# A change to a kernel

A Trainium2 kernel in raw Bass. Each change is traced through the code before it is run; then its result is given, and at the end why.

## The inputs

From the reference program:

~~~python
D_MODEL = 1024
BATCH = 1
SEQ = 256
DEPTH = 2
HEAD_DIM = 64
MOBA_HEADS = 8
DSA_HEADS = 8
MOBA_BLOCK = 256
MOBA_TOPK = 3
MOBA_QCHUNK = 32
DSA_TOPK = 256
DSA_QBLOCK = 128
IDX_HEADS = 4
IDX_DIM = 64
REL_BUCKETS = 32
REL_MAX_DIST = 1024
MLA_HEADS = 16
MLA_Q_RANK = 384
MLA_KV_RANK = 256
MLA_NOPE = 64
MLA_ROPE = 32
MLA_V = 64
MLA_QK = MLA_NOPE + MLA_ROPE
MLA_QBLOCK = 128
ROPE_BASE = 10000.0
D_FF_DENSE = 2816
N_EXPERTS = 8
TOP_K = 2
D_FF_EXPERT = 3584
EPS = 1e-6
EVEN_IN_SIZES = [MOBA_HEADS * HEAD_DIM] * 3 + [DSA_HEADS * HEAD_DIM] * 3 + [IDX_HEADS * IDX_DIM, IDX_DIM, IDX_HEADS]
D_IN_EVEN = sum(EVEN_IN_SIZES)
ODD_IN_SIZES = [MLA_Q_RANK, MLA_KV_RANK, MLA_ROPE]
D_IN_ODD = sum(ODD_IN_SIZES)
kernel_name = "hybrid_moba_dsa_mla_moe"
_drawn_inputs = setup_inputs
def setup_inputs(seed: int = 0) -> dict:
    key = jax.random.key(seed)
    ks = iter(jax.random.split(key, 40))
    f32 = jnp.float32
    def w(shape, fan_in):
        return jax.random.normal(next(ks), shape, f32) * (fan_in ** -0.5)
    def gain(shape):
        return 1.0 + 0.1 * jax.random.normal(next(ks), shape, f32)
    NE = (DEPTH + 1) // 2
    NO = DEPTH // 2
    return {
        "x": jax.random.normal(next(ks), (BATCH, SEQ, D_MODEL), f32),
        "rel_bias": 0.5 * jax.random.normal(next(ks), (REL_BUCKETS, MOBA_HEADS + DSA_HEADS), f32),
        "mix_norm_e": gain((NE, D_MODEL)),
        "w_in_e": w((NE, D_MODEL, D_IN_EVEN), D_MODEL),
        "moba_q_norm": gain((NE, HEAD_DIM)),
        "moba_k_norm": gain((NE, HEAD_DIM)),
        "dsa_q_norm": gain((NE, HEAD_DIM)),
        "dsa_k_norm": gain((NE, HEAD_DIM)),
        "w_out_e": w((NE, (MOBA_HEADS + DSA_HEADS) * HEAD_DIM, D_MODEL), (MOBA_HEADS + DSA_HEADS) * HEAD_DIM),
        "ffn_norm_e": gain((NE, D_MODEL)),
        "w_gate_e": w((NE, D_MODEL, D_FF_DENSE), D_MODEL),
        "w_up_e": w((NE, D_MODEL, D_FF_DENSE), D_MODEL),
        "w_down_e": w((NE, D_FF_DENSE, D_MODEL), D_FF_DENSE),
        "mix_norm_o": gain((NO, D_MODEL)),
        "w_in_o": w((NO, D_MODEL, D_IN_ODD), D_MODEL),
        "q_a_norm": gain((NO, MLA_Q_RANK)),
        "kv_a_norm": gain((NO, MLA_KV_RANK)),
        "w_uq": w((NO, MLA_Q_RANK, MLA_HEADS * MLA_QK), MLA_Q_RANK),
        "w_ukv": w((NO, MLA_KV_RANK, MLA_HEADS * (MLA_NOPE + MLA_V)), MLA_KV_RANK),
        "mla_q_norm": gain((NO, MLA_QK)),
        "mla_k_norm": gain((NO, MLA_QK)),
        "w_out_o": w((NO, MLA_HEADS * MLA_V, D_MODEL), MLA_HEADS * MLA_V),
        "ffn_norm_o": gain((NO, D_MODEL)),
        "w_router": w((NO, D_MODEL, N_EXPERTS), D_MODEL),
        "b_router": 0.01 * jax.random.normal(next(ks), (NO, N_EXPERTS), f32),
        "w_gate_o": w((NO, N_EXPERTS, D_MODEL, D_FF_EXPERT), D_MODEL),
        "w_up_o": w((NO, N_EXPERTS, D_MODEL, D_FF_EXPERT), D_MODEL),
        "w_down_o": w((NO, N_EXPERTS, D_FF_EXPERT, D_MODEL), D_FF_EXPERT),
    }
def setup_inputs(seed=0):
    import zlib
    import numpy as np
    out = dict(_drawn_inputs(seed))
    spreads = {}
    factors = {}
    for name, (base, spread) in spreads.items():
        noise = np.random.default_rng([zlib.crc32(name.encode()), seed]).standard_normal(out[name].shape)
        drawn = base * np.exp(spread * noise) if base else spread * noise
        out[name] = __import__('jax').numpy.asarray(drawn.astype(out[name].dtype))
    for name, factor in factors.items():
        out[name] = (out[name] * factor).astype(out[name].dtype)
    return out
~~~

## The kernel

This version passes the check below. Parts that the changes do not touch are left out, as marked.

~~~python
import concourse.bass as bass
from concourse import mybir
from contextlib import ExitStack
P = 128
S = 256
TT = S // P
D = 1024
DC = D // P
HD = 64
NH = 16
IDXH = 4
BUCKETS = 32
FFD = 2816
QR, KVR, ROPE = 384, 256, 32
QKD = 96
NE = 8
FFE = 3584
# ... lines 18 to 21 left out
K_ID, K_IOTA, K_TRI, K_ONES = 0, 128, 256, 384
# ... lines 23 to 26 left out
LOG = 384
# ... lines 28 to 31 left out
NT = 512
G_MIX_E, G_FFN_E, G_MIX_O, G_FFN_O, G_QA, G_KVA, G_HEAD, G_MLA, G_ROWS = 0, 8, 16, 24, 32, 35, 37, 41, 43
IDXW = IDXH * HD + HD + IDXH
FF_TILES = -(-FFD // NT)
FE_TILES = FFE // NT
HALF = P // 2
PAIRS = NE // 2
EW = FFE
PAIR_CHUNKS = 48
PHASES = ((False, "g"), (False, "u"), (True, "g"), (True, "u"), (False, "d"), (True, "d"))
SG, SU, DOWN, SMALL_DOWNS = 16, 24, 32, 40
E_PLACES = 11
Q = P // 4
QW = EW // 4
QB = QW // P
L_TILES, S_TILES = 3, 2
# ... lines 48 to 53 stand in the diff
SPARE_PICK_AT = 16
GROUPS = 4
LG0 = 5
GH = NH // GROUPS
def hybrid_trunk(nc, x, rel_bias, mix_norm_e, w_in_e, moba_q_norm, moba_k_norm, dsa_q_norm,
# ... lines 59 to 63 left out
    def rows(w, r0, k, c0, n):
        return w[0][r0:r0 + k * P, c0:c0 + n].rearrange("(k p) n -> p k n", p=P)
    chunks = []
    def plan(aps):
        first = len(chunks)
        chunks.extend(aps)
        return first
    IN_TILES = [(6 * NT, IDXW)] + [(n * NT, NT) for n in range(6)]
    IN_TURN = [0, 1, 2, None, 3, 4, None]
    C_IN = plan([rows(w_in_e, kh * 512, 4, c, n) for c, n in IN_TILES for kh in range(2)])
    C_OUTE = plan([rows(w_out_e, kh * 512, 4, n * NT, NT) for kh in range(2) for n in range(2)])
    FF_W = [min(NT, FFD - j * NT) for j in range(FF_TILES)]
    C_FF = plan([rows((w_gate_e, w_up_e)[u], kh * 512, 4, j * NT, FF_W[j]) for j in range(FF_TILES)
# ... lines 77 to 84 left out
    C_MOE = len(chunks)
    with ExitStack() as ctx:
        sems = {}
        def sem(name):
            if name not in sems:
                sems[name] = ctx.enter_context(nc.semaphore(name))
            return sems[name]
# ... lines 92 to 99 left out
        X = sb("X", [P, TT, D])
        a_hi = sb("a_hi", [P, DC, S], f32r)
        a_hi_at = nc.sbuf_base - 4 * DC * S
# ... lines 103 to 115 left out
        iota = cst[:, K_IOTA:K_IOTA + P]
# ... lines 117 to 120 left out
        def place(at, name, shape, dt=f32):
            n = 1
            for v in shape[1:]:
                n *= v
            assert at + n <= arena_words, (name, at + n)
            return nc.alloc_sbuf_tensor_at(name, shape, dt, offset=base + 4 * at), at + n
        xn, z = place(0, "xn", [P, TT, D])
        v0, _ = place(0, "v0", [P, TT, NH * HD])
# ... lines 129 to 133 left out
        grow, _ = place(z1 - 512, "grow", [G_ROWS, P])
        lg, z2 = place(z1, "lg", [P, 4, LOG])
        pT, _ = place(z2, "pT", [P, 2, LOG])
# ... lines 137 to 145 left out
        lg_last, _ = place(z2, "lg_last", [P, LOG])
        brow, z1 = place(z1, "brow", [16, LOG])
        bias_in, z1 = place(z1, "bias_in", [BUCKETS + 1, LOG + 16])
        z0 = TT * D
# ... lines 150 to 152 left out
        hn, z = place(z, "hn", [P, 2, TT, NT])
        v1, _ = place(0, "v1", [P, TT, NH * 64])
        latn, z = place(z0, "latn", [P, TT, QR + KVR])
        rot, _ = place(z0, "rot", [P, 2, TT * GH * ROPE])
        latT, z = place(z, "latT", [P, 5, S])
        lg1, z1 = place(z0, "lg1", [P, 4, LOG])
# ... lines 159 to 163 left out
        kpj, _ = place(z, "kpj", [P, TT * ROPE])
# ... lines 165 to 168 left out
        EB = FFE // P - DC
        e_hi0, z = place(z0, "e_hi", [P, EB, P], f32r)
        e_lo0, z = place(z, "e_lo", [P, EB, P], f32r)
        y_hi, z = place(z, "y_hi", [P, D], f32r)
        y_lo, z = place(z, "y_lo", [P, D], f32r)
        sge, z = place(z, "sge", [P, 4, NT])
        backT, z = place(z, "backT", [P, S], f32r)
# ... lines 176 to 193 stand in the diff
        PS = ctx.enter_context(nc.psum_tensor("PS", [P, 8, NT], f32))
        bias_dram = nc.dram_tensor("bias_scratch", [16, LOG], f32)
        raw_full = [sem(f"raw_full{i}") for i in range(RAW)]
        ex_full = [sem(f"ex_full{i}") for i in range(E_PLACES)]
        hi_done, lo_done, mm_done = sem("hi_done"), sem("lo_done"), sem("mm_done")
# ... lines 199 to 207 left out
        for c in range(C_MOE):
# ... lines 209 to 213 left out
        def spanned(i):
            return [s for s in range(RAW + STG) if s * CW < (i + 1) * EW and (s + 1) * CW > i * EW]
        FREED = {n: max(freed[s] for s in spanned(i)) for n, i in ((0, 0), (1, 4), (4, 1), (5, 5), (6, 2), (7, 6), (8, 7), (9, 3))}
        def place_of(n):
            return RING[n % E_PLACES]
        def landed(n):
            return ex_full[n % E_PLACES], 16 * (n // E_PLACES + 1)
        def before(n):
            m = n - E_PLACES
# ... lines 223 to 233 stand in the diff
        def e_block(f, low=False):
            if f < EB:
                return (e_lo0 if low else e_hi0)[:, f, :]
            return (a_lo if low else a_hi)[:, f - EB, P:2 * P]
        def e_four(t_tile, b, low=False):
# ... lines 239 to 242 left out
        def turned_blocks(e, T, j):
            f0, n = 16 * T, E_BLOCKS[T]
            return e[:, f0:f0 + 4 * n, j * Q:(j + 1) * Q].rearrange("p (g b) i -> p b g i", b=n)
        def turned_bank(bank, T):
            n = E_BLOCKS[T]
            return PS[:, bank, 0:n * P].rearrange("p (b g i) -> p b g i", b=n, i=Q)
# ... lines 249 to 272 left out
        NQ = NT // 2
        LAST_QUARTERS, ROUTE_BANK = (2, 0), 4
        LAST_TURN = ((7, 0), (3, 0))
        block = ctx.enter_context(nc.Block())
        @block.sync
        def _(sp):
            for c, src in enumerate(chunks):
                if c < 2:
                    cols = slice(c * NT, (c + 1) * NT)
                    sp.dma_start(X[:, :, cols], x[0].rearrange("(t p) d -> p t d", p=P)[:, :, cols])\
                        .then_inc(sem(f"x_in{c}"), 16)
                if c == 2:
                    sp.dma_start(cst[:, P:K_ALL], consts[:, P:K_ALL]).then_inc(sem("cst_in"), 16)
                    sp.dma_start(bias_in[:, 0:LOG], buckets).then_inc(sem("buckets_in"), 16)
                    sp.dma_start(bias_in[0:BUCKETS, LOG:LOG + 16], rel_bias).then_inc(sem("buckets_in"), 16)
                if c >= RAW:
                    sp.wait_ge(mm_done, c - RAW + 1)
# ... lines 290 to 292 left out
            def expert_chunk(p, k, e):
                n = p * PAIR_CHUNKS + k
                at = k % 8
                if n >= E_PLACES:
                    sp.wait_ge(mm_done, C_MOE + before(n) + 1)
                if k >= DOWN:
                    rows_g = w_down_o[0][bass.ds(e, 1), at // 2 * QW:(at // 2 + 1) * QW, :]
# ... lines 300 to 304 left out
                if n == LAST:
                    sp.dma_start(dst[:, :, 0:LAST_AT], src[:, :, 0:LAST_AT]).then_inc(landed(n)[0], 16)
                    sp.dma_start(dst[:, :, LAST_AT:EW], src[:, :, LAST_AT:EW]).then_inc(sem("last_full"), 16)
                else:
                    sp.dma_start(dst, src).then_inc(landed(n)[0], 16)
# ... lines 310 to 314 left out
            for n in range(E_PLACES - 1):
                if n == 2:
                    sp.wait_ge(sem("at_olo"), NH)
                if n in FREED:
                    sp.wait_ge(mm_done, FREED[n])
                expert_chunk(0, n, 0)
            sp.wait_ge(sem("hn_set"), 3)
            sp.wait_ge(mm_done, C_ROUTE + 1)
            for n in range(E_PLACES - 1, SG):
                expert_chunk(0, n, 0)
            sp.wait_ge(sem("order_set"), 1)
# ... lines 326 to 328 left out
            def spare_chunk(i, k, e):
                slot = k % RAW
                sp.wait_ge(mm_done, M_SPARE + k - RAW + 1 + i * SPARE_CHUNKS)
# ... lines 332 to 334 left out
                elif k < SPARE_DOWN:
                    w = (w_gate_o, w_up_o)[k // 2 % 2]
                    src = w[0][bass.ds(e, 1), (k % 2) * 512:(k % 2) * 512 + 512, FFE - NT:FFE]
# ... lines 338 to 344 left out
                sp.dma_start(raw[:, slot, :].rearrange("p (k n) -> p k n", k=src.shape[1]), src)\
                    .then_inc(raw_full[slot], 16)
            sp.wait_ge(sem("need_set"), 1)
            most = sp.value_load(need[0:1, SPARES:SPARES + 1], min_val=-S, max_val=S)
            with sp.If(most > 0):
                sp.wait_ge(sem("moe_add"), 8 * PAIRS)
                with sp.Fori(0, SPARES) as e:
                    tokens = sp.value_load(need[0:1, bass.ds(e, 1)], min_val=-S, max_val=S)
                    with sp.If(tokens > 0):
                        expert = sp.value_load(order[0:1, bass.ds(e, 1)], min_val=0, max_val=NE - 1)
                        for k in range(SPARE_CHUNKS):
                            spare_chunk(e, k, expert)
                    with sp.Else():
                        sp.wait_ge(mm_done, M_SPARE + e * SPARE_CHUNKS)
# ... lines 359 to 368 stand in the diff
            nsplit = [0]
            def split(c):
                assert nsplit[0] == c
                nsplit[0] += 1
# ... lines 373 to 378 left out
                nc.scalar.activation(w_r[:, hi_slot(c), 0:n], raw[:, c % RAW, 0:n], ACT.Copy).then_inc(hi_done, 1)
# ... lines 380 to 382 left out
            def norm_evac(q, half):
                for c in (2 * half, 2 * half + 1):
                    act.wait_ge(sem("norm_t"), 4 * q + c + 1)
                    for d in range(2):
                        dc = 2 * c + d
                        nc.scalar.activation(a_hi[:, dc, :], PS[:, 4 + c, d * S:(d + 1) * S], ACT.Copy,
                                             scale=gain[:, 8 * q + dc:8 * q + dc + 1]).then_inc(sem("norm_hi"), 1)
            def norm_squares(q, half):
# ... lines 391 to 394 left out
                cols = slice(half * NT, (half + 1) * NT)
# ... lines 396 to 403 left out
            def pair_step(s):
# ... lines 405 to 409 left out
                if 2 <= s < NH // 2 + 2:
                    for h in (2 * s - 4, 2 * s - 3):
# ... lines 412 to 414 left out
                        nc.scalar.activation(pT[:, h % 2, :], PS[:, 6, 0:LOG], ACT.Copy).then_inc(sem("at_pt"), 1)
# ... lines 416 to 605 left out
            def group_evac(g, half):
                for h in range(GH * g + 2 * half, GH * g + 2 * half + 2):
                    act.wait_ge(sem("grp_tr"), h + 1)
                    for s, col in enumerate((G_ROWS + 4, G_MLA + 1)):
                        nc.scalar.activation(qkT[0:QKD, h, s * S:(s + 1) * S], PS[0:QKD, turn_group_bank(h), s * S:(s + 1) * S],
                                             ACT.Copy, scale=gain[0:QKD, col:col + 1]).then_inc(sem("grp_ev"), 1)
            for g in range(GROUPS):
# ... lines 613 to 624 left out
                nc.scalar.activation(v1[:, :, g * GH * 64:(g + 1) * GH * 64].rearrange("p t (h n) -> p t h n", h=GH),
                                     kv[:, :, :, 64:128], ACT.Copy).then_inc(sem("v_read"), 1)
# ... lines 627 to 638 left out
            def turned(c, n):
                act.wait_ge(sem("norm_t"), 12 + c + 1)
                nc.scalar.activation(xT[:, 2 * c:2 * c + n, :], PS[:, 4 + c, 0:n * S].rearrange("p (d t) -> p d t", d=n),
                                     ACT.Copy).then_inc(sem("xt_act"), 1)
            def quarter_squares(q, t):
                act.wait_ge(sem("resid"), 6 + q)
                cols = slice(NT + q * NQ, NT + (q + 1) * NQ)
                dst = nst[:, 3, 2 + t:3 + t] if q else st[:, 2 + t:3 + t]
                nc.scalar.activation(junk[:, t, 0:NQ], X[:, t, cols], ACT.Square, accum_out=dst).then_inc(sem("norm_ss"), 1)
            def gathered_first():
                act.wait_ge(sem("moe_gath"), 1)
                nc.scalar.activation(xe[:, 0:4, 0:L_CAP], PS[:, FIRST_GATHER[0], 0:4 * L_CAP].rearrange("p (d t) -> p d t", d=4), ACT.Copy)\
                    .then_inc(sem("x_act"), 1)
            def gathered_small():
                act.wait_ge(sem("moe_gath"), 3)
                nc.scalar.activation(xe[:, :, L_CAP:X_CAP], PS[:, GATHER_S0, :].rearrange("p (d t) -> p d t", d=DC), ACT.Copy)\
                    .then_inc(sem("x_act"), 1)
            def gathered(p):
                for i in (0, 2):
                    act.wait_ge(sem("moe_gath"), 3 * p + i + 1)
                    a, b = GATHERED[i]
                    nc.scalar.activation(xe[:, a:b, :], PS[:, GATHER[i], 0:(b - a) * X_CAP].rearrange("p (d t) -> p d t", d=b - a),
                                         ACT.Copy).then_inc(sem("x_act"), 1)
            def large_silu(p, j):
                act.wait_ge(mm_done, C_MOE + p * PAIR_CHUNKS + 8)
                nc.scalar.activation(e_l[:, j, :], two_banks(LARGE_GATE[j]), ACT.Silu).then_inc(sem("l_silu"), 1)
            def large_turned(p, j):
                act.wait_ge(sem("l_tr"), 3 * p + j + 1)
                nc.scalar.activation(e_l[:, j, :], two_banks(LARGE_UP[j]), ACT.Copy).then_inc(sem("l_ev"), 1)
            def small_silu(p, j):
                act.wait_ge(mm_done, C_MOE + p * PAIR_CHUNKS + SU)
                nc.scalar.activation(e_s[:, j, :], two_banks(SMALL_GATE[j]), ACT.Silu).then_inc(sem("s_silu"), 1)
            def small_turned(p, j):
                act.wait_ge(sem("s_tr"), 2 * p + j + 1)
# ... lines 673 to 683 stand in the diff
                for j in range(L_TILES):
                    large_silu(p, j)
                for j in range(L_TILES):
                    large_turned(p, j)
                for j in range(S_TILES):
                    small_silu(p, j)
                for j in range(S_TILES):
# ... lines 691 to 694 left out
                small_result(p)
            def spare(i):
                for k in range(SPARE_CHUNKS):
                    act.wait_ge(raw_full[k % RAW], F_SPARE[k % RAW] + 16 * (k // RAW + 1) + i * (16 * SPARE_CHUNKS // RAW))
                    act.wait_ge(mm_done, M_SPARE + k - STG + 1 + i * SPARE_CHUNKS)
                    nc.scalar.activation(w_r[:, RAW + k % STG, :], raw[:, k % RAW, :], ACT.Copy).then_inc(hi_done, 1)
                    if k == 3:
                        for h in range(2):
                            act.wait_ge(sem("spare_gath"), 2 * i + h + 1)
                            nc.scalar.activation(a_hi[:, 4 * h:4 * h + 4, 0:P],
                                                 PS[:, 4 + h, :].rearrange("p (d t) -> p d t", d=4), ACT.Copy)\
# ... lines 706 to 738 left out
            with act.If(most > 0):
                act.wait_ge(sem("moe_add"), 8 * PAIRS)
# ... lines 741 to 752 left out
        def _(dve):
# ... lines 754 to 777 left out
            def first_gain():
                dve.wait_ge(sem("gain0_tr"), 1)
                nc.vector.tensor_copy(gain[:, 0:DC], PS[:, 0, 0:DC]).then_inc(sem("gain0_copy"), 1)
            def gains():
                dve.wait_ge(sem("gain_tr"), 1)
                nc.vector.tensor_copy(gain[:, DC:G_ROWS], PS[:, 2, DC:G_ROWS]).then_inc(sem("gain_copy"), 1)
# ... lines 784 to 1092 left out
            def group_squares(g):
                dve.wait_ge(sem("grp_sq"), 2 * g + 1)
                nc.vector.tensor_reduce(st[:, 80:80 + TH], sq1[:, 0:TT * QR].rearrange("p (a n) -> p a n", n=QKD),
                                        AX.X, ALU.add).then_inc(sem("grp_sqread"), 1)
                dve.wait_ge(sem("grp_sq"), 2 * g + 2)
                nc.vector.tensor_reduce(st[:, 80 + TH:96],
                                        sq1[:, TT * QR:TT * QR + TH * 64].rearrange("p (a n) -> p a n", n=64),
                                        AX.X, ALU.add).then_inc(sem("grp_sqread"), 1)
# ... lines 1101 to 1110 left out
            def group_queries(g):
# ... lines 1112 to 1117 left out
                nc.vector.tensor_tensor(group_rows(g)[0], PS[:, qb:qb + 2, 0:GH * QKD].rearrange("p t (h n) -> p t h n", h=GH),
                                        rq.unsqueeze(3).to_broadcast([P, TT, GH, QKD]), ALU.mult).then_inc(sem("item_read"), 1)
            def group_keys(g):
# ... lines 1121 to 1124 left out
                nc.vector.tensor_tensor(k4[:, :, :, 0:64], kv[:, :, :, 0:64],
                                        rk.unsqueeze(3).to_broadcast([P, TT, GH, 64]), ALU.mult).then_inc(sem("item_read"), 1)
# ... lines 1127 to 1148 left out
            def gained(c0, n, first):
                cols = slice(c0, c0 + n)
                dve.wait_ge(sem("resid"), first)
                nc.vector.tensor_tensor(xn[:, :, cols], X[:, :, cols], ffg[:, cols].unsqueeze(1).to_broadcast([P, TT, n]),
                                        ALU.mult).then_inc(sem("hn_set"), 1)
            def last_residual(q):
                cols = slice(NT + q * NQ, NT + (q + 1) * NQ)
# ... lines 1156 to 1223 left out
            def by_size():
# ... lines 1225 to 1245 left out
                nc.vector.tensor_copy(order[:, NE:SPARES], row(4)[0:1, 0:PAIRS]).then_inc(sem("order_set"), 1)
# ... lines 1247 to 1262 left out
            def gates():
                dve.wait_ge(sem("top_exp"), 1)
                step(nc.vector.tensor_tensor(R(4), R(4), R(6), ALU.mult))
                step(nc.vector.tensor_reduce(st[:, 42:44], R(4), AX.X, ALU.add))
                step(nc.vector.reciprocal(st[:, 40:42], st[:, 42:44]))
                step(nc.vector.tensor_tensor(R(4), R(4), st[:, 40:42].unsqueeze(2).to_broadcast([P, TT, NE]), ALU.mult))
            def picks(i, n):
                for t in range(TT):
                    ins = nc.vector.tensor_scalar(pick[:, t, :], iota[:, :], pos[:, t, bass.ds(i, 1)],
                                                  nst[:, 3, 10 + t:11 + t], ALU.is_equal, ALU.mult)
                ins.then_inc(sem(n), 1)
            def gather_picks(p, large, small):
                for t in range(TT):
                    if large:
                        ins = nc.vector.tensor_scalar(xpick[:, t, 0:L_CAP], iota[:, 0:L_CAP], pos[:, t, p:p + 1],
                                                      nst[:, 3, 10 + t:11 + t], ALU.is_equal, ALU.mult)
                    if small:
                        ins = nc.vector.tensor_scalar(xpick[:, t, L_CAP:X_CAP], iota[:, 0:S_CAP], pos[:, t, p + PAIRS:p + PAIRS + 1],
                                                      nst[:, 3, 10 + t:11 + t], ALU.is_equal, ALU.mult)
                ins.then_inc(sem("moe_pick"), 1)
            def gated_picks(dst, e, c, n, done):
                slots = [P, P // n, n]
                for t in range(TT):
                    ins = nc.vector.tensor_scalar(dst[:, t, :].rearrange("p (a s) -> p a s", s=n),
                                                  iota[:, 0:n].unsqueeze(1).to_broadcast(slots), pos[:, t, bass.ds(e, 1)],
# ... lines 1288 to 1298 stand in the diff
                dve.wait_ge(sem("moe_gath"), 2)
                nc.vector.tensor_copy(xe[:, 4:8, 0:L_CAP], PS[:, FIRST_GATHER[1], 0:4 * L_CAP].rearrange("p (d t) -> p d t", d=4))\
                    .then_inc(sem("x_dve"), 1)
            def gathered(p):
                dve.wait_ge(sem("moe_gath"), 3 * p + 2)
# ... lines 1304 to 1319 stand in the diff
                nc.vector.tensor_tensor(e_l[:, j, :], two_banks(LARGE_UP[j]), e_l[:, j, :], ALU.mult).then_inc(sem("l_mul"), 1)
            def small_mul(p, j):
# ... lines 1322 to 1330 stand in the diff
                    large_mul(p, j)
                if p:
                    for g in range(4):
                        add_back(2 * p - 1, g, BACK_S[g])
                back(p)
                if follow:
                    gather_picks(p + 1, True, True)
                for j in range(S_TILES):
                    small_mul(p, j)
                if follow:
# ... lines 1341 to 1347 stand in the diff
            def spare(i):
                picks(i + NE, "spare_pick")
                gated_picks(pickg, i + NE, i, P, "spare_pickg")
                for k in range(SPARE_CHUNKS):
                    dve.wait_ge(hi_done, H_SPARE + k + 1 + i * SPARE_CHUNKS)
# ... lines 1353 to 1419 left out
        def _(pool):
            def heads(h0, n, logits):
                for h in range(h0, h0 + n):
                    if h == NH + FFG_AT:
                        pool.wait_ge(sem("grp_tr"), NH)
                        pool.dma_start(ffg[:, :], ffn_norm_o.to_broadcast([P, D])).then_inc(sem("ffg_in"), 16)
# ... lines 1426 to 1429 left out
            for m, src in enumerate((mla_q_norm, mla_k_norm)):
                pool.dma_start(grow[G_MLA + m:G_MLA + m + 1, :].rearrange("r (a n) -> r a n", a=2),
                               src[:, 0:64].unsqueeze(1).to_broadcast([1, 2, 64])).then_inc(sem("rows_in"), 16)
            for m, src in enumerate((moba_q_norm, moba_k_norm, dsa_q_norm, dsa_k_norm)):
                pool.dma_start(grow[G_HEAD + m:G_HEAD + m + 1, :].rearrange("r (a n) -> r a n", a=2),
                               src.unsqueeze(1).to_broadcast([1, 2, HD])).then_inc(sem("rows_in"), 16)
# ... lines 1436 to 1441 left out
            pool.dma_start(gate_bias[:, :], b_router.to_broadcast([P, NE])).then_inc(sem("bias8_in"), 16)
            heads(0, NH, lg)
            pool.wait_ge(sem("resid"), 4)
            pool.dma_start(gbc[:, 0, :], mla_q_norm[:, 64:QKD].to_broadcast([P, ROPE])).then_inc(sem("gbc_in"), 16)
            pool.dma_start(gbc[:, 1, :], mla_k_norm[:, 64:QKD].to_broadcast([P, ROPE])).then_inc(sem("gbc_in"), 16)
            heads(NH, NH, lg1)
        @block.tensor
        def _(pe):
# ... lines 1450 to 1459 left out
            def part(c, first, last, k0, kn, n, bank, xh=a_hi, xl=a_lo, norm=None, amid=None):
                def body(hi, lo, low_ready):
                    for t in range(TT):
                        for k in range(kn):
                            kk = k0 + k
                            if norm is not None and t == 0:
                                pe.wait_ge(sem("norm_lo"), 8 * norm + kk + 1)
# ... lines 1467 to 1572 left out
            nc.tensor.transpose(PS[:, 0, 0:DC], grow[0:DC, :], cst[0:DC, K_ID:K_ID + DC]).then_inc(sem("gain0_tr"), 1)
# ... lines 1574 to 1707 left out
            for q in range(FFD // 256):
                pe.wait_ge(sem("ff_lo"), q + 1)
                def body(hi, lo, low_ready):
                    for half in range(2):
                        cols = slice(half * NT, (half + 1) * NT)
# ... lines 1713 to 1792 left out
            def out_quarter(c, q, kh):
                pe.wait_ge(hi_done, parts_done(c))
                pe.wait_ge(lo_done, parts_done(c))
                cols = slice(q * NQ, (q + 1) * NQ)
                hi = w_r[:, hi_slot(c), 0:4 * NT].rearrange("p (k n) -> p k n", k=4)
                lo = w_r[:, c % RAW, 0:4 * NT].rearrange("p (k n) -> p k n", k=4)
                for t in range(TT):
                    out = PS[:, LAST_QUARTERS[q] + t, 0:NQ]
                    for k in range(4):
                        kk = 4 * kh + k
# ... lines 1803 to 1806 left out
            def last_turn(c):
                for d in range(2):
                    for t in range(TT):
                        dc = 2 * c + d
                        bank, at = LAST_TURN[d] if c == 3 else (4 + c, d * S)
# ... lines 1812 to 1868 left out
            def gather_first():
                pe.wait_ge(sem("moe_pick"), 1)
                for h in range(2):
                    for d in range(4):
                        dc = 4 * h + d
                        for t in range(TT):
                            ins = nc.tensor.matmul(PS[:, FIRST_GATHER[h], d * L_CAP:(d + 1) * L_CAP], xn[:, t, dc * P:(dc + 1) * P],
                                                   xpick[:, t, 0:L_CAP], start=t == 0, stop=t == 1)
                    ins.then_inc(sem("moe_gath"), 1)
            def gather_small():
                pe.wait_ge(sem("moe_pick"), 2)
                for dc in range(DC):
                    for t in range(TT):
                        ins = nc.tensor.matmul(PS[:, GATHER_S0, dc * S_CAP:(dc + 1) * S_CAP], xn[:, t, dc * P:(dc + 1) * P],
                                               xpick[:, t, L_CAP:X_CAP], start=t == 0, stop=t == 1)
                ins.then_inc(sem("moe_gath"), 1)
            def gather(p):
                pe.wait_ge(sem("moe_pick"), p + 2)
                for i, (a, b) in enumerate(GATHERED):
                    for dc in range(a, b):
                        for t in range(TT):
                            ins = nc.tensor.matmul(PS[:, GATHER[i], (dc - a) * X_CAP:(dc - a + 1) * X_CAP],
                                                   xn[:, t, dc * P:(dc + 1) * P], xpick[:, t, :], start=t == 0, stop=t == 1)
                    ins.then_inc(sem("moe_gath"), 1)
            def turn_picks(p):
                pe.wait_ge(sem("moe_pickg"), p + 1)
                for j, (bank, off) in enumerate(PICKS):
# ... lines 1896 to 1917 stand in the diff
                if k == 0 and j == 0:
                    pe.wait_ge(sem("x_act"), 2 * p + 2 if p else 1)
                    if p:
# ... lines 1921 to 1933 stand in the diff
                    pe.wait_ge(sem("l_silu"), 3 * p + j)
                elif k == SG and j == 0:
                    pe.wait_ge(sem("l_silu"), 3 * p + 3)
                elif k == SG:
# ... lines 1938 to 1944 stand in the diff
                    pe.wait_ge(sem("s_ev"), 2 * p + 2)
            def tile_products(p, k, j):
                small, kind = PHASES[k // 8]
# ... lines 1948 to 1969 stand in the diff
                n = p * PAIR_CHUNKS + k
                pe.wait_ge(*landed(n))
                tile_waits(p, k, 0)
                acts = e_s if small else e_l
# ... lines 1974 to 1985 stand in the diff
                    ins = nc.tensor.transpose(PS[:, bank + kk // 4, kk % 4 * P:(kk % 4 + 1) * P],
                                              e[:, j, :].rearrange("p (r k) -> p k r", k=QB)[:, kk, :], ident)
                return ins
            def turn_large(p, j):
                pe.wait_ge(sem("l_mul"), 3 * p + j + 1)
                turn(e_l, j, LARGE_UP[j]).then_inc(sem("l_tr"), 1)
            def turn_small(p, j):
                pe.wait_ge(sem("s_mul"), 2 * p + j + 1)
                turn(e_s, j, SMALL_UP[j]).then_inc(sem("s_tr"), 1)
            def pair(p, follow):
                n = p * PAIR_CHUNKS
# ... lines 1997 to 2017 left out
                if p:
                    pe.wait_ge(sem("moe_add"), 8 * p)
# ... lines 2020 to 2039 left out
                if not follow:
                    pe.wait_ge(sem("moe_add"), 8 * p + 4)
# ... lines 2042 to 2066 left out
            def spare(i):
# ... lines 2068 to 2095 left out
                for s in range(4):
                    t, half = s // 2, s % 2
                    cols = slice(half * NT, (half + 1) * NT)
# ... lines 2099 to 2106 left out
            pe.wait_ge(sem("moe_add"), 8 * PAIRS)
# ... lines 2108 to 2135 left out
    half = ROPE // 2
    freqs = np.float32(10000.0) ** (-np.arange(half, dtype=np.float32) / np.float32(half))
    ang = np.arange(S, dtype=np.float32)[:, None] * freqs
    for at, f in ((K_COS, np.cos), (K_SIN, np.sin)):
# ... lines 2140 to 2167 left out
~~~

## The check

Each version is built for the chip and then run in the instruction-level simulator with its race detector on. The run must end, and the outputs must be finite and agree with the reference within bounds. A version can fail by a data race, a semaphore race, a deadlock, NaN or inf, wrong values, a read of memory that it has not written, or a refusal by the build. The simulator fills memory that was never written with NaN and refuses most reads of bytes that still belong to an earlier tile.

## Change 1, to the kernel above

~~~diff
--- before.py
+++ after.py
@@ -48,6 +48,8 @@
 L_CAP, S_CAP = L_TILES * Q, S_TILES * Q
 X_CAP = L_CAP + S_CAP
 YC = D // 4
+HALF_TILE = P // 2
+L_BLOCKS, BLOCKS = 2, 3
 SPARES = NE + PAIRS
 SPARE_DOWN = 4 * FE_TILES
 SPARE_CHUNKS = SPARE_DOWN + FFE // P // 2
@@ -176,18 +178,18 @@
         pickg = cst[:, K_TRI:K_TRI + S].rearrange("p (t s) -> p t s", t=TT)
         pick = cst[:, K_MASK:K_MASK + S].rearrange("p (t s) -> p t s", t=TT)
         e_l, z = place(z0, "e_l", [P, L_TILES, QW])
-        y_l, _ = place(z0, "y_l", [P, L_TILES, YC])
+        y_l, _ = place(z0, "y_l", [P, NT + YC])
         rt, _ = place(z0, "rt", [P, 9, TT * NE * NE])
-        y_s, _ = place(z, "y_s", [P, S_TILES, YC])
-        gpick, _ = place(z + S_TILES * YC, "gpick", [P, TT, L_TILES + S_TILES, P])
+        y_s, _ = place(z, "y_s", [P, NT])
+        gpick, _ = place(z + NT, "gpick", [P, TT, BLOCKS, P])
         e_s, z = place(z, "e_s", [P, S_TILES, QW])
-        back_s, z = place(z, "back_s", [P, S_TILES, S])
+        back_s, z = place(z, "back_s", [P, S])
         places, z2 = place(z, "places", [P, 3, EW])
         xT, z1 = place(z + 2 * EW, "xT", [P, DC, S])
         ffg, _ = place(z1, "ffg", [P, D])
         junk, _ = place(z2, "junk", [P, TT, NT])
         xe = nc.alloc_sbuf_tensor_at("xe", [P, DC, X_CAP], f32, offset=a_hi_at)
-        back_l = nc.alloc_sbuf_tensor_at("back_l", [P, L_TILES, S], f32, offset=a_hi_at + 4 * DC * X_CAP)
+        back_l = nc.alloc_sbuf_tensor_at("back_l", [P, L_BLOCKS, S], f32, offset=a_hi_at + 4 * DC * X_CAP)
         xpick = cst[:, K_MASK:K_MASK + TT * X_CAP].rearrange("p (t s) -> p t s", t=TT)
         rt_last = nm[:, :, :].rearrange("p a b -> p (a b)")
         wr = cst[:, K_COS:K_COS + DC * NE].rearrange("p (k n) -> p k n", k=DC)
@@ -223,11 +225,11 @@
             return m + 1 if m % PAIR_CHUNKS >= DOWN and m % 2 == 0 else m
         LAST = PAIRS * PAIR_CHUNKS - 1
         LAST_AT = NT + D
-        LARGE_GATE, LARGE_UP, LARGE_DOWN = (2, 4, 0), (6, 2, 4), (0, 1, 6)
-        SMALL_GATE, SMALL_UP, SMALL_DOWN = (0, 6), (2, 4), (7, 5)
+        LARGE_GATE, LARGE_UP, LARGE_DOWN = (2, 4, 0), (6, 2, 4), (0, 1)
+        SMALL_GATE, SMALL_UP, SMALL_DOWN = (0, 6), (2, 4), 7
         FIRST_GATHER, GATHER, GATHER_S0 = (4, 5), (2, 3, 4), 6
         GATHERED = ((0, 3), (3, 6), (6, 8))
-        PICKS = ((2, 0), (2, S), (3, 0), (4, 0), (4, S))
+        PICKS = ((2, 0), (2, S), (4, 0))
         BACK_L, BACK_S, LAST_BACK = (0, 1, 2, 3), (2, 3, 4, 5), (0, 1, 2, 3)
         def two_banks(b):
             return PS[:, b:b + 2, :].rearrange("p a n -> p (a n)")[:, 0:QW]
@@ -359,10 +361,10 @@
                         for slot in range(RAW):
                             sp.sem_inc(raw_full[slot], 16 * SPARE_CHUNKS // RAW)
                 sp.wait_ge(sem("spare_add"), 4 * SPARES)
-            for g in range(4):
-                cols = slice(g * YC, (g + 1) * YC)
-                sp.wait_ge(sem("moe_add"), 8 * PAIRS - 3 + g)
-                sp.dma_start(out[0].rearrange("(t p) d -> p t d", p=P)[:, :, cols], X[:, :, cols]).then_inc(sem("stored"), 16)
+            for b in range(4):
+                t, cols = b // 2, slice(b % 2 * NT, (b % 2 + 1) * NT)
+                sp.wait_ge(sem("moe_add"), 8 * PAIRS - 3 + b)
+                sp.dma_start(out[0].rearrange("(t p) d -> p t d", p=P)[:, t, cols], X[:, t, cols]).then_inc(sem("stored"), 16)
             sp.wait_ge(sem("stored"), 4 * 16)
         @block.scalar
         def _(act):
@@ -673,11 +675,11 @@
                 nc.scalar.activation(e_s[:, j, :], two_banks(SMALL_UP[j]), ACT.Copy).then_inc(sem("s_ev"), 1)
             def large_result(p):
                 act.wait_ge(mm_done, C_MOE + p * PAIR_CHUNKS + SMALL_DOWNS)
-                for j in range(L_TILES):
-                    nc.scalar.activation(y_l[:, j, :], PS[:, LARGE_DOWN[j], 0:YC], ACT.Copy).then_inc(sem("l_y"), 1)
+                nc.scalar.activation(y_l[:, 0:NT], PS[:, LARGE_DOWN[0], :], ACT.Copy).then_inc(sem("l_y"), 1)
+                nc.scalar.activation(y_l[:, NT:NT + YC], PS[:, LARGE_DOWN[1], 0:YC], ACT.Copy).then_inc(sem("l_y"), 1)
             def small_result(p):
                 act.wait_ge(mm_done, C_MOE + (p + 1) * PAIR_CHUNKS)
-                nc.scalar.activation(y_s[:, 0, :], PS[:, SMALL_DOWN[0], 0:YC], ACT.Copy).then_inc(sem("s_y0"), 1)
+                nc.scalar.activation(y_s[:, :], PS[:, SMALL_DOWN, :], ACT.Copy).then_inc(sem("s_y"), 1)
             def pair(p, follow):
                 if p == 0:
                     gathered_small()
@@ -1288,11 +1290,12 @@
                                                   comb[:, t, bass.ds(c, 1)], ALU.is_equal, ALU.mult)
                 ins.then_inc(sem(done), 1)
             def return_picks(p):
+                if p:
+                    dve.wait_ge(mm_done, C_MOE + p * PAIR_CHUNKS)
                 for t in range(TT):
-                    for e, j0, n in ((p, 0, L_TILES), (p + PAIRS, L_TILES, S_TILES)):
-                        ins = nc.vector.tensor_scalar(gpick[:, t, j0:j0 + n, :].rearrange("p j (a s) -> p j a s", s=Q),
-                                                      iota[:, 0:n * Q].rearrange("p (j s) -> p j s", s=Q).unsqueeze(2)
-                                                      .to_broadcast([P, n, 4, Q]),
+                    for j, (e, s0, n) in enumerate(((p, 0, HALF_TILE), (p, HALF_TILE, Q), (p + PAIRS, 0, HALF_TILE))):
+                        ins = nc.vector.tensor_scalar(gpick[:, t, j, :].rearrange("p (a s) -> p a s", s=n),
+                                                      iota[:, s0:s0 + n].unsqueeze(1).to_broadcast([P, P // n, n]),
                                                       pos[:, t, e:e + 1], comb[:, t, e:e + 1], ALU.is_equal, ALU.mult)
                 ins.then_inc(sem("moe_pickg"), 1)
             def gathered_first():
@@ -1304,16 +1307,14 @@
                 a, b = GATHERED[1]
                 nc.vector.tensor_copy(xe[:, a:b, :], PS[:, GATHER[1], 0:(b - a) * X_CAP].rearrange("p (d t) -> p d t", d=b - a))\
                     .then_inc(sem("x_dve"), 1)
-            def add_back(n, g, bank):
-                cols = slice(g * YC, (g + 1) * YC)
-                dve.wait_ge(sem("moe_sc"), 4 * n + g + 1)
-                nc.vector.tensor_tensor(X[:, :, cols], X[:, :, cols], PS[:, bank, :].rearrange("p (t n) -> p t n", t=TT), ALU.add)\
-                    .then_inc(sem("moe_add"), 1)
+            def add_back(n, b, bank):
+                t, cols = b // 2, slice(b % 2 * NT, (b % 2 + 1) * NT)
+                dve.wait_ge(sem("moe_sc"), 4 * n + b + 1)
+                nc.vector.tensor_tensor(X[:, t, cols], X[:, t, cols], PS[:, bank, :], ALU.add).then_inc(sem("moe_add"), 1)
             def back(p):
                 dve.wait_ge(sem("moe_turn"), p + 1)
-                nc.vector.tensor_copy(back_l[:, 0:2, :], PS[:, PICKS[0][0], :].rearrange("p (j s) -> p j s", j=2)).then_inc(sem("moe_back"), 1)
-                nc.vector.tensor_copy(back_l[:, 2, :], PS[:, PICKS[2][0], 0:S]).then_inc(sem("moe_back"), 1)
-                nc.vector.tensor_copy(back_s[:, :, :], PS[:, PICKS[3][0], :].rearrange("p (j s) -> p j s", j=2)).then_inc(sem("moe_back"), 1)
+                nc.vector.tensor_copy(back_l[:, :, :], PS[:, PICKS[0][0], :].rearrange("p (j s) -> p j s", j=2)).then_inc(sem("moe_back"), 1)
+                nc.vector.tensor_copy(back_s[:, :], PS[:, PICKS[2][0], 0:S]).then_inc(sem("moe_back"), 1)
             def large_mul(p, j):
                 dve.wait_ge(sem("l_silu"), 3 * p + j + 1)
                 dve.wait_ge(mm_done, C_MOE + p * PAIR_CHUNKS + SG)
@@ -1322,9 +1323,6 @@
                 dve.wait_ge(sem("s_silu"), 2 * p + j + 1)
                 dve.wait_ge(mm_done, C_MOE + p * PAIR_CHUNKS + DOWN)
                 nc.vector.tensor_tensor(e_s[:, j, :], two_banks(SMALL_UP[j]), e_s[:, j, :], ALU.mult).then_inc(sem("s_mul"), 1)
-            def small_result(p):
-                dve.wait_ge(mm_done, C_MOE + (p + 1) * PAIR_CHUNKS)
-                nc.vector.tensor_copy(y_s[:, 1, :], PS[:, SMALL_DOWN[1], 0:YC]).then_inc(sem("s_y1"), 1)
             def pair(p, follow):
                 return_picks(p)
                 for j in range(L_TILES):
@@ -1341,7 +1339,6 @@
                     gathered(p + 1)
                 for g in range(4):
                     add_back(2 * p, g, BACK_L[g])
-                small_result(p)
                 if not follow:
                     for g in range(4):
                         add_back(2 * p + 1, g, LAST_BACK[g])
@@ -1896,22 +1893,27 @@
                     for t in range(TT):
                         ins = nc.tensor.transpose(PS[:, bank, off + t * P:off + (t + 1) * P], gpick[:, t, j, :], ident)
                 ins.then_inc(sem("moe_turn"), 1)
-            def bring_back(of, y, tiles, banks):
+            def bring_back(of, y, tail_of, tail_y, banks):
                 for t in range(TT):
-                    for j in range(tiles):
-                        for g in range(4):
-                            rows_g = slice(g * Q, (g + 1) * Q)
-                            ins = nc.tensor.matmul(PS[:, banks[g], t * YC:(t + 1) * YC], of[rows_g, j, t * P:(t + 1) * P],
-                                                   y[rows_g, j, :], start=j == 0, stop=j == tiles - 1)
-                            if t == TT - 1 and j == tiles - 1:
-                                ins.then_inc(sem("moe_sc"), 1)
+                    rows_t = slice(t * P, (t + 1) * P)
+                    for c in range(2):
+                        rows_c = slice(c * HALF_TILE, (c + 1) * HALF_TILE)
+                        ins = nc.tensor.matmul(PS[:, banks[2 * t + c], :], of[rows_c, rows_t], y[rows_c, :],
+                                               start=True, stop=tail_y is None)
+                        if tail_y is None:
+                            ins.then_inc(sem("moe_sc"), 1)
+                    for g in (0, 2, 1, 3) if tail_y is not None else ():
+                        rows_g = slice(g * Q, (g + 1) * Q)
+                        ins = nc.tensor.matmul(PS[:, banks[2 * t + g // 2], g % 2 * YC:(g % 2 + 1) * YC], tail_of[rows_g, rows_t],
+                                               tail_y[rows_g, :], start=False, stop=g % 2 == 1)
+                        if g % 2:
+                            ins.then_inc(sem("moe_sc"), 1)
             def back_large(p):
-                pe.wait_ge(sem("l_y"), L_TILES * (p + 1))
-                bring_back(back_l, y_l, L_TILES, BACK_L)
+                pe.wait_ge(sem("l_y"), L_BLOCKS * (p + 1))
+                bring_back(back_l[:, 0, :], y_l[:, 0:NT], back_l[:, 1, :], y_l[:, NT:NT + YC], BACK_L)
             def back_small(p, banks):
-                pe.wait_ge(sem("s_y0"), p + 1)
-                pe.wait_ge(sem("s_y1"), p + 1)
-                bring_back(back_s, y_s, S_TILES, banks)
+                pe.wait_ge(sem("s_y"), p + 1)
+                bring_back(back_s, y_s, None, None, banks)
             def two_rows(block, f):
                 return block.rearrange("p (q r k) -> p q k r", r=P, k=2)[:, f // 2, f % 2, :]
             def tile_waits(p, k, j):
@@ -1921,13 +1923,11 @@
                         pe.wait_ge(sem("x_dve"), p + 1)
                         pe.wait_ge(sem("moe_add"), 8 * p - 4)
                 elif k == 0 and j == 1:
-                    if p:
-                        pe.wait_ge(sem("s_y1"), p)
-                    else:
+                    if not p:
                         pe.wait_ge(sem("x_dve"), 1)
                 elif k == 8 and j == 0:
                     if p:
-                        pe.wait_ge(sem("s_y0"), p)
+                        pe.wait_ge(sem("s_y"), p)
                     else:
                         pe.wait_ge(sem("x_act"), 2)
                 elif k == 8:
@@ -1938,7 +1938,7 @@
                     pe.wait_ge(sem("l_ev"), 3 * p + 1)
                 elif k == SU:
                     pe.wait_ge(sem("l_ev"), 3 * p + 2 + j)
-                    pe.wait_ge(sem("moe_back"), 3 * p + 2 + j)
+                    pe.wait_ge(sem("moe_back"), 2 * p + 1 + j)
                 elif k == DOWN and j == 0:
                     pe.wait_ge(sem("s_silu"), 2 * p + 2)
                 elif k == SMALL_DOWNS and j == 0:
@@ -1948,22 +1948,25 @@
                 at = k % 8
                 w = place_of(p * PAIR_CHUNKS + k)
                 tile_waits(p, k, j)
-                x0 = (L_CAP if small else 0) + j * Q
                 bank = {"g": (LARGE_GATE, SMALL_GATE), "u": (LARGE_UP, SMALL_UP)}[kind][small][j]
+                if j < 2:
+                    x0, n, of = (L_CAP if small else 0), HALF_TILE, lambda g: (2 * g + j) * QW
+                else:
+                    x0, n, of = HALF_TILE, Q, lambda g: g * QW
                 for c0, c in ((0, NT), (NT, QW - NT)):
-                    for g in range(4):
-                        ins = nc.tensor.matmul(PS[g * Q:(g + 1) * Q, bank + c0 // NT, 0:c], xe[:, at, x0:x0 + Q],
-                                               w[:, g * QW + c0:g * QW + c0 + c], start=at == 0, stop=at == DC - 1)
+                    for g in range(P // n):
+                        ins = nc.tensor.matmul(PS[g * n:(g + 1) * n, bank + c0 // NT, 0:c], xe[:, at, x0:x0 + n],
+                                               w[:, of(g) + c0:of(g) + c0 + c], start=at == 0, stop=at == DC - 1)
                 return ins
             def gate_up(p, k):
                 pe.wait_ge(*landed(p * PAIR_CHUNKS + k))
                 for j in range(S_TILES if PHASES[k // 8][0] else L_TILES):
                     ins = tile_products(p, k, j)
                 ins.then_inc(mm_done, 1)
-            def down_columns(n, kk, g):
-                if kk < 3 or (kk == 3 and g < 2):
-                    return place_of(n)[:, kk * D + g * YC:kk * D + (g + 1) * YC]
-                return place_of(n + 1)[:, kk * D + g * YC - EW:kk * D + (g + 1) * YC - EW]
+            def down_columns(n, kk, c0, c):
+                if kk * D + c0 + c <= EW:
+                    return place_of(n)[:, kk * D + c0:kk * D + c0 + c]
+                return place_of(n + 1)[:, kk * D + c0 - EW:kk * D + c0 + c - EW]
             def down(p, k):
                 small, _ = PHASES[k // 8]
                 G, half = k % 8 // 2, k % 2
@@ -1974,12 +1977,17 @@
                 for kk in range(3, QB) if half else range(3):
                     if n == LAST and kk == 5:
                         pe.wait_ge(sem("last_full"), 16)
-                    for j in range(S_TILES if small else L_TILES):
-                        bank = (SMALL_DOWN if small else LARGE_DOWN)[j]
+                    first, last = G == 0 and kk == 0, G == 3 and kk == QB - 1
+                    at = kk * P + G // 2 * HALF_TILE
+                    for c in range(2):
+                        ins = nc.tensor.matmul(PS[c * HALF_TILE:(c + 1) * HALF_TILE, SMALL_DOWN if small else LARGE_DOWN[0], :],
+                                               acts[:, G % 2, at:at + HALF_TILE], down_columns(n - half, kk, c * NT, NT),
+                                               start=first, stop=last)
+                    if not small:
+                        at = kk * P + G * Q
                         for g in range(4):
-                            ins = nc.tensor.matmul(PS[g * Q:(g + 1) * Q, bank, 0:YC],
-                                                   acts[:, j, kk * P + G * Q:kk * P + (G + 1) * Q], down_columns(n - half, kk, g),
-                                                   start=G == 0 and kk == 0, stop=G == 3 and kk == QB - 1)
+                            ins = nc.tensor.matmul(PS[g * Q:(g + 1) * Q, LARGE_DOWN[1], 0:YC], acts[:, 2, at:at + Q],
+                                                   down_columns(n - half, kk, g * YC, YC), start=first, stop=last)
                 ins.then_inc(mm_done, 1)
             def turn(e, j, bank):
                 for kk in range(QB):
~~~

### Trace

1. The hunks in the diff's order.
 - Constants: `HALF_TILE` = 64, `L_BLOCKS` = 2, `BLOCKS` = 3.
 - Arena: `y_l` [128, 768], `y_s` [128, 512], `gpick` with 3 blocks, `back_s` [128, 256], `back_l` [128, 2, 256]; `places`, `xT`, `ffg` and `junk` move down 256 words.
 - Banks: `LARGE_DOWN` (0, 1), `SMALL_DOWN` 7, `PICKS` three entries in banks 2 and 4.
 - Store: four DMAs by (token tile, column half), on `moe_add`.
 - ACT: two `l_y` per pair; one `s_y`.
 - DVE: `return_picks` gains a wait on `mm_done`; `add_back` goes by (t, half); `back` gives two `moe_back`; `small_result` goes.
 - PE: `bring_back` uses 64-row blocks plus a 32-row tail; waits are renamed; `tile_products`, `down_columns` and `down` use 64-slot blocks.

2. Arena. QW = 896, so `e_l` is 2688 words and `e_s` 1792. `y_l` is 768 words, as before, inside `e_l`. `y_s` is 512, and `gpick` starts at `z + NT` as before, with 2*3*128 = 768 words, ending at z+1280 inside `e_s`. `back_l` starts 1280 words into the 2048 of `a_hi` and takes 512: it fits. `places` starts 256 words earlier, where the second half of the old `back_s` was, just past the new `back_s`; `xT`, `ffg` and `junk` keep their relation to it. Whether the moved `ffg` or `places` meets a live attention buffer depends on lines 159 to 168, which are left out. The printed guards are `sp.wait_ge(sem("at_olo"), NH)` before chunk 2 and `pool.wait_ge(sem("grp_tr"), NH)` before `ffg`. This stays a small unknown.

3. Gate and up. For j = 0, `of(g)` = 2g*896: rows 0-63 hold slots 0-63 of quarter 0, rows 64-127 those of quarter 2. j = 1 gives quarters 1 and 3. j = 2 has n = 32, x0 = 64: slots 64-95, with quarter g on rows 32g. Small uses x0 = 96, 64 slots, j = 0, 1. All 128 output rows of both banks are written. Outputs start at 0/64 or 0/32/64/96, which the Trainium skill (TensorE) gives as the column-tile starts. `start` clears only the written quadrants of the bank, so the groups of one bank do not clear each other.

4. Down. `turn` leaves column kk*128 + old row, with F = r*7 + kk within a quarter. For G = 3 the code reads block `G % 2` = 1 at offset `G // 2 * 64` = 64: quarter 2*1+1 = 3. G = 0, 1, 2 give (0,0), (1,0), (0,64), also right. The tail reads block 2 at kk*128 + 32G, right. Columns: kk = 3, c = 0 gives 3072+512 = 3584 <= EW, hence the first place; c = 1 starts at 0 of the next. In the tail, g = 1 ends at 3584 and g = 2 starts the next place at 0. On the last chunk, columns 0-1535 cover the rest of kk = 3 and kk = 4, and kk = 5 waits for `last_full`. This closes.

5. Down banks. Bank 0 holds two 64-row halves of 512 columns and bank 1 four 32-row groups of 256. Banks 0 and 1 were `SMALL_GATE[0]`; `k == DOWN and j == 0` waits `s_silu` 2p+2. Bank 7 belonged to `SMALL_GATE[1]`, under the same wait. `start` is true at G = 0, kk = 0 only, once for each quadrant. ACT reads banks 0 and 1 after `mm_done` reaches SMALL_DOWNS and bank 7 after the pair's end.

6. Removed `s_y1`. Was its wait at k = 0, j = 1 still needed? It guarded bank 5 of `LARGE_GATE[1]` against the old second small result. Bank 5 now holds none; bank 7 is next written at k = 8, j = 0, after `pe.wait_ge(sem("s_y"), p)`. At p = 1 that is 1, given by pair 0. `back_small` waits p+1. Counts agree.

7. `return_picks`. DVE formerly learned that `e_s` was free from its own `small_result`. Now `dve.wait_ge(mm_done, C_MOE + p * PAIR_CHUNKS)` precedes the `gpick` writes: for p = 1, all 48 chunks of pair 0. The old copy waited for that same value in nearly the same place, after `add_back(2*p, ...)`, so no new cycle arises. ACT's `y_s` words lie below `gpick`. Blocks: iota 0-63 twice, 64-95 four times, small 0-63 twice; after the transpose the rows match the replicated slots of `y_l` and `y_s`.

8. `back`. The first copy takes all of bank 2, `off` 0 and 256, into `back_l`; the second takes 256 columns of bank 4. At SU the wait is 2p+1+j: j = 0 writes banks 2-3 after the first copy, j = 1 writes 4-5 after the second. For p = 3 that is 7 and 8, the total. Every copied column has been transposed into.

9. `bring_back`, values. For t = 0, c = 0 a K = 64 product from rows 0-63 fills bank `banks[0]` with `start=True`; c = 1 uses rows 64-127 and `banks[1]`. The tail visits g = 0, 2, 1, 3: g = 0 adds to columns 0-255 of `banks[0]`, g = 1 to 256-511, g = 2 and 3 likewise in `banks[1]`. All written bits are set by the c products, so the tail accumulates. `stop` is false on g = 0; the Trainium skill (PSUM) says the last flag has no observable effect. `moe_sc` rises at g = 1 then g = 3, so the order is b = 0, 1, 2, 3, four per call.

10. `bring_back`, row tiles. Do two row tiles write one bank at once? c = 0 (rows 0-63) and g = 0 (rows 0-31) share rows. But g = 0 (rows 0-31) and g = 1 (rows 32-63) both write `banks[0]`, with only g = 2 between them and no wait. Before, each row tile had its own bank, `banks[g]`. The Trainium skill (PSUM) warns that two TensorE writes from different row tiles of one tiling mode into one bank × quadrant collide on silicon. Matmuls start and end in program order, but that alone does not separate them in time. The interleaved order spaces the pair without ordering it. Whether the simulator's detector treats two instructions of the same queue as unordered is not settled by any printed line; their bytes are disjoint. This remains the live suspicion.

11. `add_back` and store. Bank b holds token tile b//2, half b%2, and the same mapping is used for X and for the store. The store waits 29+b; pair 3's last adds raise `moe_add` from 28 to 32. Repeated adds to one X block are ordered through PE's waits: `8 * p - 4`, `8 * p`, and `8 * p + 4` before the last back.

12. `y_l`, `y_s` and waits. `l_y` rises twice per pair and the wait is 2(p+1), so banks 0 and 1 are read before `BACK_L` overwrites them. `y_l` overwrites `e_l` only once the large downs have finished. PE's pair body (1997-2039) is partly left out; the banks used are subsets of the earlier ones except that `LARGE_DOWN[0]` and `SMALL_DOWN` are wider, and those are covered in step 5.

13. Weighing. Index maps, counts and bank releases close. The riskiest new access is the tail product of g = 1 into the bank that g = 0 writes: values close by the set bits from `start=True`, and program order on one queue is the only order. A bank-conflict report there is the first possible failure, followed by an overlap through the shifted arena. The forecast is a pass, with a data race as the main alternative.

Verdict before the run: it passes the check (chance of passing: 68 in 100).

### Result

The version failed with a data race.

~~~text
PsumBankConflict: PSUM bank conflict (core 0): PE WRITE(PS) and the earlier PE WRITE(PS) both use PSUM bank 0, partitions 0-31, and nothing orders them: the earlier instruction is PE instruction #2693 and engine PE is only synchronized with PE instructions through #2676. PSUM collision: two Tensor Engine matmuls from different row tiles (stationary operands at SBUF partitions 0 and 32, tiling mode 32x128) write the same PSUM bank quadrant (partitions 0-127 and 0-127) without ordering. The PE array runs different row tiles of one tiling mode concurrently; on trn2 this is NRT error 1004 (PSUM_COLLISION) at 4 or more fp32 columns per matmul and silently wrong sums at 1-2 columns.
Prior Instruction I-7377 :  PE Matmult out=[dt.float32@PS_set:[[4096, 128], [1, 256]]] in=[dt.float32@y_l_96_set+512:[[768, 32], [1, 256]], dt.float32@back_l_107_set+256:[[512, 32], [1, 128]]] start_tensor_calc=False stop_tensor_calc=False tile_size=(32, 128) tile_position=(0, 0) 
Current Instruction I-7379 :  PE Matmult out=[dt.float32@PS_set+256:[[4096, 128], [1, 256]]] in=[dt.float32@y_l_96_set+25088:[[768, 32], [1, 256]], dt.float32@back_l_107_set+16640:[[512, 32], [1, 128]]] start_tensor_calc=False stop_tensor_calc=True tile_size=(32, 128) tile_position=(32, 0)  update:S[moe_sc]++1
~~~

## Trying a fix

Step 10 found this fault. I-7377 is the g = 0 tail product (stationary rows 0-31) and I-7379 is g = 1 (rows 32-63). Both write `banks[0]`, bank 0, for t = 0, with only g = 2 between them. In bank 1, g = 2 and g = 3 repeat it, as does t = 1. The repair must make g = 1 and g = 3 wait until g = 0 and g = 2 complete.

~~~diff
--- before.py
+++ after.py
@@ -1894,5 +1894,5 @@
                         ins = nc.tensor.transpose(PS[:, bank, off + t * P:off + (t + 1) * P], gpick[:, t, j, :], ident)
                 ins.then_inc(sem("moe_turn"), 1)
-            def bring_back(of, y, tail_of, tail_y, banks):
+            def bring_back(of, y, tail_of, tail_y, banks, tails=0):
                 for t in range(TT):
                     rows_t = slice(t * P, (t + 1) * P)
@@ -1904,12 +1904,13 @@
                             ins.then_inc(sem("moe_sc"), 1)
                     for g in (0, 2, 1, 3) if tail_y is not None else ():
+                        if g == 1:
+                            pe.wait_ge(sem("tail_sc"), tails + 2 * (t + 1))
                         rows_g = slice(g * Q, (g + 1) * Q)
                         ins = nc.tensor.matmul(PS[:, banks[2 * t + g // 2], g % 2 * YC:(g % 2 + 1) * YC], tail_of[rows_g, rows_t],
                                                tail_y[rows_g, :], start=False, stop=g % 2 == 1)
-                        if g % 2:
-                            ins.then_inc(sem("moe_sc"), 1)
+                        ins.then_inc(sem("moe_sc" if g % 2 else "tail_sc"), 1)
             def back_large(p):
                 pe.wait_ge(sem("l_y"), L_BLOCKS * (p + 1))
-                bring_back(back_l[:, 0, :], y_l[:, 0:NT], back_l[:, 1, :], y_l[:, NT:NT + YC], BACK_L)
+                bring_back(back_l[:, 0, :], y_l[:, 0:NT], back_l[:, 1, :], y_l[:, NT:NT + YC], BACK_L, 2 * TT * p)
             def back_small(p, banks):
                 pe.wait_ge(sem("s_y"), p + 1)
~~~

The products g = 0 and g = 2 raise `tail_sc`, and PE waits for both before g = 1 and g = 3. Each pair adds four; the waits are 4p + 2 and 4p + 4, so no count is unreachable. `moe_sc` keeps its four rises. One semaphore is added where `s_y0` and `s_y1` became `s_y`. The 64-row products use separate banks. The main remaining risks are a later race in pairs 1 to 3, or a conflict between the 64-row and 32-row modes. Chance of passing: 85 in 100.

The patched version passed the check.

The pass confirms that the two `tail_sc` waits remove the reported conflict, and the check found no other fault; the patched version was not run on a chip. It cures the fault and keeps the change's layout. "The repair must make g = 1 and g = 3 wait" is too strong: a bank for each row tile would also do. The single wait orders slightly more than the rule asks: g = 1 waits for g = 2 too, though they use different banks.

## Why change 1 failed

The rule is on the Trainium skill's PSUM page: different row tiles of one tiling mode must not write one bank × quadrant at once, and software must order them. Before change 1 these lines were protected by `banks[g]`, which gave each 32-row tile its own bank.

A chip would be harmed: the skill measured error 1004 at 4 or more fp32 columns, and these matmuls write 256. The chip was not run.

The trace in hindsight. Step 10 reached the exact pair and even the protection lost, then left it open because the detector's treatment of one queue was "not settled". Step 13 weighed it down to a pass with "program order on one queue is the only order".

The assumption was that queue order might suffice and that disjoint bytes might excuse the pair. The check fails a version on any data race, and software has to order such row tiles. The TensorE page says row tiles run concurrently, starting about 4 ns apart, so the g = 2 matmul between gives no order. That made a race the forecast.

The second worry, of steps 2 and 13, was the arena moved down by 256 words. The patched version keeps that shift and passed, so the check found no fault there. Counts rechecked in steps 8, 9 and 11 hold.

To carry over. When a change regroups row-tiled matmuls (stationary operands at different start partitions), list for each PSUM bank × quadrant the row tiles that write it. Two different row tiles of one mode can collide there, and the check refuses them, unless the second is made to wait for the first to complete; disjoint columns and queue order do not replace that wait.
